# A change to a kernel

A Trainium2 kernel in raw Bass. Each change is traced through the code before it is run; then its result is given, and at the end why.

## The inputs

From the reference program:

~~~python
D_MODEL = 1024
BATCH = 1
SEQ = 256
DEPTH = 2
CHUNK = 64
Q_BLOCK = 128
N_MIXERS = 2
ATTN_HEADS = 8
ATTN_HEAD_DIM = D_MODEL // (2 * ATTN_HEADS)
ALIBI_MAX_BIAS = 8.0
MLSTM_INNER = 2 * D_MODEL
MLSTM_HEADS = 4
MLSTM_HEAD_DIM = MLSTM_INNER // MLSTM_HEADS
MLSTM_CONV = 4
QKV_BLOCK = 4
FFN_DENSE = ((8 * D_MODEL // 3 + 127) // 128) * 128
N_EXPERTS = 8
TOP_K = 2
FFN_EXPERT = 7 * D_MODEL // 2
N_ATTN_LAYERS = (DEPTH + 1) // 2
N_MLSTM_LAYERS = DEPTH // 2
NORM_EPS = 1e-6
kernel_name = 'hybrid_diffattn_mlstm_moe_trunk'
_drawn_inputs = setup_inputs
def setup_inputs(seed: int = 0) -> dict:
    key = jax.random.key(seed)
    ks = jax.random.split(key, 32)
    f32 = jnp.float32
    D, NA, NM = D_MODEL, N_ATTN_LAYERS, N_MLSTM_LAYERS
    DI, NH, DA = MLSTM_INNER, MLSTM_HEADS, ATTN_HEAD_DIM
    G = DI // QKV_BLOCK
    def nrm(k, shape, scale):
        return jax.random.normal(k, shape, f32) * scale
    b_gate = jnp.concatenate([nrm(ks[19], (NM, NH), 0.1),
                              jnp.linspace(3.0, 6.0, NH, dtype=f32)[None, :] + nrm(ks[20], (NM, NH), 0.1)], axis=-1)
    return {
        'x': nrm(ks[0], (BATCH, SEQ, D), 1.0),
        'c': nrm(ks[1], (BATCH, D), 1.0),
        'mod_w': nrm(ks[2], (DEPTH, D, 6 * D), D ** -0.5),
        'mod_b': nrm(ks[3], (DEPTH, 6 * D), 0.02),
        'norm_g': 1.0 + nrm(ks[4], (DEPTH, 4, D), 0.05),
        'attn_w_in': nrm(ks[5], (NA, D, 3 * D), D ** -0.5),
        'attn_w_out': nrm(ks[6], (NA, D, D), D ** -0.5),
        'attn_lambda': nrm(ks[7], (NA, 4, DA), 0.1),
        'attn_subln': 1.0 + nrm(ks[8], (NA, 2 * DA), 0.05),
        'ffn_w_gate': nrm(ks[9], (NA, D, FFN_DENSE), D ** -0.5),
        'ffn_w_up': nrm(ks[10], (NA, D, FFN_DENSE), D ** -0.5),
        'ffn_w_down': nrm(ks[11], (NA, FFN_DENSE, D), FFN_DENSE ** -0.5),
        'mlstm_w_in': nrm(ks[12], (NM, D, 2 * DI), D ** -0.5),
        'mlstm_conv_w': nrm(ks[13], (NM, MLSTM_CONV, DI), MLSTM_CONV ** -0.5),
        'mlstm_conv_b': nrm(ks[14], (NM, DI), 0.02),
        'mlstm_w_q': nrm(ks[15], (NM, G, QKV_BLOCK, QKV_BLOCK), QKV_BLOCK ** -0.5),
        'mlstm_w_k': nrm(ks[16], (NM, G, QKV_BLOCK, QKV_BLOCK), QKV_BLOCK ** -0.5),
        'mlstm_w_v': nrm(ks[17], (NM, G, QKV_BLOCK, QKV_BLOCK), QKV_BLOCK ** -0.5),
        'mlstm_w_gate': nrm(ks[18], (NM, 3 * DI, 2 * NH), (3 * DI) ** -0.5),
        'mlstm_b_gate': b_gate,
        'mlstm_skip': 1.0 + nrm(ks[21], (NM, DI), 0.05),
        'mlstm_norm': 1.0 + nrm(ks[22], (NM, DI), 0.05),
        'mlstm_w_out': nrm(ks[23], (NM, DI, D), DI ** -0.5),
        'moe_w_router': nrm(ks[24], (NM, D, N_EXPERTS), D ** -0.5),
        'moe_b_router': nrm(ks[25], (NM, N_EXPERTS), 0.01),
        'moe_w_gate': nrm(ks[26], (NM, N_EXPERTS, D, FFN_EXPERT), D ** -0.5),
        'moe_w_up': nrm(ks[27], (NM, N_EXPERTS, D, FFN_EXPERT), D ** -0.5),
        'moe_w_down': nrm(ks[28], (NM, N_EXPERTS, FFN_EXPERT, D), FFN_EXPERT ** -0.5),
    }
def setup_inputs(seed=0):
    import zlib
    import numpy as np
    out = dict(_drawn_inputs(seed))
    spreads = {}
    factors = {}
    for name, (base, spread) in spreads.items():
        noise = np.random.default_rng([zlib.crc32(name.encode()), seed]).standard_normal(out[name].shape)
        drawn = base * np.exp(spread * noise) if base else spread * noise
        out[name] = __import__('jax').numpy.asarray(drawn.astype(out[name].dtype))
    for name, factor in factors.items():
        out[name] = (out[name] * factor).astype(out[name].dtype)
    return out
~~~

## The kernel

This version passes the check below. Parts that the changes do not touch are left out, as marked.

~~~python
from collections import namedtuple
from contextlib import ExitStack
from functools import partial
import concourse.bass as bass
from concourse import mybir
ALU = mybir.AluOpType
ACT = mybir.ActivationFunctionType
F32 = mybir.dt.float32
I32 = mybir.dt.int32
U32 = mybir.dt.uint32
AX_X = mybir.AxisListType.X
P = 128
D = 1024
KT = D // P
S = 256
TT = S // P
# ... lines 17 to 24 left out
E = 8
FE = 7 * D // 2
# ... lines 27 to 35 left out
SLOTS = 7
SLOT = 4096
WC = 512
DK = SLOT // D
DOWN_CHUNKS = [2, 2, 2, 4, 4, 4, 4]
UB = 4
# ... lines 42 to 59 left out
PLAN = chunk_plan()
# ... lines 61 to 75 left out
EJ = FE // WC
FIRST = E - 1
RANKS = [0] + [(i + 1) // 2 if i % 2 else E - i // 2 for i in range(1, E)]
STEP = WC // P
WIDTHS = [P // 2] + list(range(P, S + 1, 16))
COARSE = [P // 2, P, P + P // 2, S]
HALF = P // 2
THIRD = RANKS.index(3)
GROUPS = [[RANKS.index(r) for r in places] for places in ([1, 3, 5, 7], [2, 4, 6])]
WIDE_WIDTHS = list(range(P, S + 1, 16))
# ... lines 86 to 107 stand in the diff
    for s in range(n + 2):
        if s < n:
            order += [(s, 0), (s, 1)]
        if s >= 2:
            order.append((s - 2, 2))
    return order
CAPS = [[min(S, (2 * S // RANKS[p] + 15) // 16 * 16) for p in places] for places in GROUPS]
ANY_BASE = [0, len(GROUPS[0])]
ANY_UNIT = [0, len(UNITS[0])]
# ... lines 117 to 124 left out
def trunk(nc, a, out):
    with ExitStack() as ctx:
        def sb(name, shape, dt=F32):
            return ctx.enter_context(nc.sbuf_tensor(name, shape, dt))
        def sem(name):
            return ctx.enter_context(nc.semaphore(name))
# ... lines 131 to 136 left out
        ident = sb("ident", [P, P])
# ... lines 138 to 141 left out
        slot_iota = sb("slot_iota", [P, S])
# ... lines 143 to 146 left out
        modc = sb("modc", [P, 2, 48])
        mul_c = sb("mul_c", [P, 4, KT])
# ... lines 149 to 194 left out
        arena = sb("arena", [P, 17712])
        at = [0]
        def area(n, first=None):
            if first is not None:
                at[0] = first
            at[0] += n
            assert at[0] <= 17712, at[0]
            return arena[:, at[0] - n:at[0]]
        xn = area(2048, 0).rearrange("p (t d) -> p t d", t=TT)
# ... lines 204 to 238 left out
        y_sum = area(TT * D).rearrange("p (t d) -> p t d", t=TT)
        logits_T = y_sum[:, 0, 0:S]
        scat_sel = area(2 * TT * S)
        scat = scat_sel[:, 0:TT * S].rearrange("p (t s) -> p t s", t=TT)
        sel = scat_sel[:, TT * S:2 * TT * S].rearrange("p (t s) -> p t s", t=TT)
        selw = area(TT * S).rearrange("p (t s) -> p t s", t=TT)
        pairs = area(2 * E * E).rearrange("p (b i e) -> p b i e", b=2, i=E)
# ... lines 246 to 255 stand in the diff
        yn = area(3 * WC).rearrange("p (i n) -> p i n", i=3)
        scat_w = area(TT * S).rearrange("p (t s) -> p t s", t=TT)
        scat_n = area(3 * S).rearrange("p (i s) -> p i s", i=3)
        assert at[0] <= 13312
        xa = area(KT * 624, 2048).rearrange("p (k s) -> p k s", k=KT)
        ya = area(KT * 624).rearrange("p (k s) -> p k s", k=KT)
        eha = [area(STEP * S).rearrange("p (k s) -> p k s", k=STEP), scat_sel.rearrange("p (k s) -> p k s", k=STEP)]
        assert at[0] <= 13312
        any_flat = xa.rearrange("p k s -> p (k s)")
        any_yw = any_flat[:, 0:TT * D].rearrange("p (t d) -> p t d", t=TT)
# ... lines 266 to 272 stand in the diff
        sel_g = scratch[:, 0:TT * 448].rearrange("p (t s) -> p t s", t=TT)
        ps = ctx.enter_context(nc.psum_tensor("ps", [P, 8, 512], F32))
        cA, cB, cC = 0, P, 2 * P
        conv_w = lambda j, t: vecs[:, cA + j * IT + t:cA + j * IT + t + 1]
        conv_b = lambda t: vecs[:, cA + 64 + t:cA + 65 + t]
        skip = lambda t: vecs[:, cA + 80 + t:cA + 81 + t]
# ... lines 279 to 353 left out
        spread = sem("spread")
# ... lines 355 to 357 left out
        group_sel = sem("group_sel")
        group_gathered = sem("group_gathered")
        group_x = sem("group_x")
        group_selw = sem("group_selw")
        group_turned = sem("group_turned")
        group_scat = sem("group_scat")
        filled = sem("filled")
        silued = sem("silued")
        mulled = sem("mulled")
        turned = sem("turned")
# ... lines 368 to 376 stand in the diff
        any_gathered = sem("any_gathered")
        any_x = sem("any_x")
        any_full = sem("any_full")
        any_silu = sem("any_silu")
        any_hidden = sem("any_hidden")
        any_down = sem("any_down")
        any_added = sem("any_added")
# ... lines 384 to 390 left out
        quarters_spread = sem("quarters_spread")
# ... lines 392 to 413 left out
        order = {(m, f): i for i, (m, f, n, r) in enumerate(PLAN)}
# ... lines 415 to 455 left out
        def sp_program(sp):
# ... lines 457 to 467 left out
            for i, (m, f, n, r) in enumerate(PLAN):
                if i >= SLOTS:
                    sp.wait_ge(*read_by[i - SLOTS])
                dst = slot_down(i % SLOTS, n) if m in ("attn_out", "down", "mlstm_out") else slot_up(i % SLOTS, n)
                sp.dma_start(dst, weights(m, f, n)).then_inc(landed[i % SLOTS], 16)
# ... lines 473 to 476 left out
            for g, places in enumerate(GROUPS):
                members = [sp.value_load(order_e[0:1, p:p + 1], min_val=0, max_val=E - 1) for p in places]
# ... lines 479 to 560 left out
        def act_program(act):
# ... lines 562 to 566 left out
            def squares_x(n, t):
# ... lines 568 to 571 left out
                act.activation(xn[:, t], x[:, t], ACT.Square, accum_out=sq_sum[:, t:t + 1]).then_inc(sq_ready, 1)
            def normed_x(t, powers):
                act.wait_ge(rstd_ready, powers)
                act.activation(xn[:, t], x[:, t], ACT.Copy, scale=rstd[:, t:t + 1]).then_inc(xn_ready, 1)
            def squares_y(n, t):
# ... lines 577 to 580 left out
                act.activation(xn[:, t], y_banks(t), ACT.Square, accum_out=sq_sum[:, t:t + 1]).then_inc(sq_ready, 1)
# ... lines 582 to 595 left out
            act.activation(cond[:, :, 31], c_cols, ACT.Silu).then_inc(cond_ready, 1)
# ... lines 597 to 604 left out
            act.activation(w_router[:, :, 0:E], ps[:, 5, 384:384 + E * KT].rearrange("p (n k) -> p k n", n=E), ACT.Copy).then_inc(tables_ready, 1)
# ... lines 606 to 616 left out
            def move_aT(h):
# ... lines 618 to 620 left out
                act.activation(aT[:, h % 2], ps[:, 4 + h % 2, 0:384], ACT.Copy).then_inc(aT_ready, 1)
# ... lines 622 to 638 left out
            for ft in range(FT):
                act.wait_ge(u_full, u + ft + 1)
                act.activation(hid[:, ft, :], ps[:, (u + ft) % UB, 0:S], ACT.Silu).then_inc(silu_ready, 1)
# ... lines 642 to 650 left out
            for h in range(MH):
# ... lines 652 to 657 left out
                act.activation(z_in(h), z_in(h), ACT.Silu).then_inc(silu_ready, 1)
# ... lines 659 to 663 left out
            act.nop().then_inc(silu_moe, 2)
            act.nop().then_inc(turn_free, 2)
            def expert(e, width):
                tiles, sw = shape_of(width)
                act.wait_ge(scat_full, e + 1)
                act.activation(scat[:, 0:tiles, :],
                               ps[:, 4, 0:tiles * S].rearrange("p (t s) -> p t s", t=tiles), ACT.Copy).then_inc(scat_ready, 1)
                if tiles == 1:
                    for j in range(EJ + 1):
                        if j < EJ:
# ... lines 674 to 676 left out
                            act.activation(hx[0:width, j % 2, 0:WC], ps[0:width, 2 * (j % 2)], ACT.Silu).then_inc(silu_moe, STEP)
                        if j:
                            m = j - 1
                            act.wait_ge(turn_full, step_count(e, m))
                            act.activation(eh[:, STEP * m:STEP * j, 0:width],
                                           ps[:, 6 + m % 2].rearrange("p (c s) -> p c s", c=STEP)[:, :, 0:width],
                                           ACT.Copy).then_inc(turn_free, STEP)
                else:
                    for ft in range(ET):
                        act.wait_ge(step_full, ft_count(e, ft))
                        act.activation(eh[:, ft, 0:width], ps[:, ft % UB, 0:width], ACT.Silu).then_inc(silu_moe, 1)
                    act.nop().then_inc(turn_free, ET)
# ... lines 689 to 694 left out
                ins.then_inc(ye_ready, 1)
            def group(g, slim):
                units = UNITS[g]
                n = len(units)
                columns = lambda u: S if slim and u.member >= SLIM_FROM[g] else WC
                def hidden(u):
# ... lines 701 to 710 stand in the diff
                            act.wait_ge(turned, u.turn - 1)
                        act.activation(hn[0:HALF, u.turn % 2, 0:columns(u)], ps[0:HALF, u.fill % UB, 0:columns(u)],
                                       ACT.Silu).then_inc(silued, 1)
                def turned_hidden(u):
                    act.wait_ge(turned, u.turn + 1)
                    earlier = [v for v in units if not v.wide and v.turn == u.turn - 2]
                    for v in earlier:
                        act.wait_ge(down_full, v.down + v.downs)
# ... lines 719 to 725 stand in the diff
                        act.wait_ge(group_turned, g + 1)
                        act.activation(scat_w, ps[:, 4].rearrange("p (t s) -> p t s", t=TT), ACT.Copy)
                        narrow = len(GROUPS[g]) - 1
                        act.activation(scat_n[:, 0:2], ps[:, 5].rearrange("p (i s) -> p i s", i=2), ACT.Copy)\
# ... lines 730 to 740 stand in the diff
                    v = ANY_UNIT[g] + s
                    for ft in range(STEP):
                        act.wait_ge(any_full, STEP * v + ft + 1)
                        if ft == 0 and s >= 2:
                            act.wait_ge(any_down, STEP * (v - 1))
                        act.activation(eha[v % 2][:, ft], ps[:, ft, 0:S], ACT.Silu).then_inc(any_silu, 1)
                for i, cap in enumerate(CAPS[g]):
                    m = ANY_BASE[g] + i
                    tiles, sw = shape_of(cap)
                    act.wait_ge(any_turned, m + 1)
                    act.activation(any_scat[:, 0:tiles], ps[:, 4, 0:tiles * S].rearrange("p (t s) -> p t s", t=tiles),
                                   ACT.Copy).then_inc(any_scattered, 1)
# ... lines 753 to 763 left out
            for t in range(TT):
                act.wait_ge(moe_done, t + 1)
                act.activation(xn[:, t], y_sum[:, t], ACT.Square, accum_out=sq_sum[:, t:t + 1]).then_inc(sq_ready, 1)
# ... lines 767 to 779 left out
        def decide(eng, loaded, choice):
# ... lines 781 to 783 left out
            def compare(choice, label):
                place, options = choice
                later = []
# ... lines 787 to 808 left out
        def pe_program(pe):
            u = Count()
            reads = Count()
            def bank():
                n = u.next()
                if n > UB:
                    pe.wait_ge(u_free, n - UB)
# ... lines 816 to 850 left out
            def mod_turn(n):
                pe.wait_ge(mod_rows_ready, n)
                pe.transpose(ps[:, 6, 0:P], mod_rows, ident[:]).then_inc(mod_turned, 1)
            def transposes(src, ready, before):
                fills = [bank() for _ in range(KT // 2)]
# ... lines 856 to 870 left out
            def project(matrix, chunks, lhs, free, between=None):
                pe.wait_ge(t_free, free)
                last = chunks[-1][0] + chunks[-1][1] - 1
# ... lines 874 to 947 left out
            def turn(h):
# ... lines 949 to 995 left out
            first = 0
# ... lines 997 to 1135 left out
            def expert(e, width):
                tiles, sw = shape_of(width)
# ... lines 1138 to 1151 left out
                def step(j):
# ... lines 1153 to 1167 left out
                    ins.then_inc(step_full, STEP)
                def turn(j, chunks_read):
# ... lines 1170 to 1176 left out
                    ins.then_inc(turn_full, STEP)
                def hidden_tile(ft):
# ... lines 1179 to 1182 left out
                    if ft >= UB:
                        pe.wait_ge(hx_ready, ft_count(e, ft - UB))
                    for half in range(2):
                        w = slot_up((2 * j + half) % SLOTS)
                        dst = ps[:, ft % UB, half * S:half * S + width]
# ... lines 1188 to 1194 left out
                def down(j):
# ... lines 1196 to 1220 left out
                else:
                    for ft in range(ET):
                        hidden_tile(ft)
                    pe.nop().then_inc(turn_full, ET)
# ... lines 1225 to 1235 left out
                ins.then_inc(spread, 1)
            pe.nop().then_inc(step_full, 2)
            pe.nop().then_inc(turn_full, 2)
            pe.wait_ge(counts_ready, 1)
            def group(g, w, slim):
                units = UNITS[g]
# ... lines 1242 to 1248 stand in the diff
                    c = GROUP_CHUNK[g][(s, part)]
                    pe.wait_ge(landed[c % SLOTS], 16 * (PRE_USES + c // SLOTS + 1))
                    return slot_up(c % SLOTS) if part < 2 else slot_down(c % SLOTS)
                def free_owed(ins):
# ... lines 1253 to 1271 stand in the diff
                    if g:
                        pe.wait_ge(group_added, g)
                    else:
                        pe.wait_ge(y_added, 1)
                    for st in range(TT):
                        for t in range(TT):
                            ins = pe.transpose(ps[:, 4, st * S + t * P:st * S + (t + 1) * P],
                                               selw_w[:, t, st * P:(st + 1) * P], ident[:])
                            if st == t == 0:
                                free_owed(ins)
                    for i in range(narrow):
                        for t in range(TT):
                            ins = pe.transpose(ps[:, 5 + i // 2, (i % 2) * S + t * P:(i % 2) * S + (t + 1) * P],
                                               selw_n[:, t, i], ident[:])
                    ins.then_inc(group_turned, 1)
# ... lines 1287 to 1294 stand in the diff
                            for ft in range(STEP):
                                if half == 0 and u.fill + ft >= UB:
# ... lines 1297 to 1303 stand in the diff
                                if half:
                                    ins.then_inc(filled, 1)
                            owed[0] += 1
                        return
                    wg, wu = arrived(s, 0), arrived(s, 1)
                    first = HALF * (u.member - 1)
                    if u.fill >= UB:
                        pe.wait_ge(mulled, u.fill - UB + 1)
# ... lines 1312 to 1326 left out
                    ins.then_inc(filled, 1)
                    owed[0] += 2
                def turn(s):
                    u = units[s]
                    pe.wait_ge(mulled, u.fill + 1)
                    if u.turn >= 2:
                        pe.wait_ge(copied, u.turn - 1)
                    if s >= 2:
                        pe.wait_ge(added, units[s - 2].down + units[s - 2].downs)
# ... lines 1336 to 1342 left out
                def down(s):
                    u = units[s]
                    wd = arrived(s, 2)
                    if u.down:
                        pe.wait_ge(added, u.down)
                    if u.wide:
                        pe.wait_ge(mulled, u.fill + u.fills)
                        for b in down_banks(g, s):
                            if b >= 2:
                                pe.wait_ge(copied, units[s + 1].turn + (1 if b == down_banks(g, s)[-1] else 0))
                            for half in range(2):
# ... lines 1354 to 1360 stand in the diff
                    elif is_slim(u):
                        pe.wait_ge(copied, u.turn + 1)
                        for k in range(STEP):
                            first = k % 2 * HALF + k // 2 * QUARTER
                            for q in range(4):
                                ins = pe.matmul(ps[QUARTER * q:QUARTER * (q + 1), 4 + u.turn % 2, 0:S],
# ... lines 1367 to 1371 left out
                    else:
                        pe.wait_ge(copied, u.turn + 1)
                        for k in range(STEP):
                            for half in range(2):
                                ins = pe.matmul(ps[half * HALF:(half + 1) * HALF, 4 + u.turn % 2], ehn[:, u.turn % 2, k],
                                                wd[:, k, half * 512:(half + 1) * 512], start=(k == 0), stop=(k == STEP - 1))
                                if k == half == 0:
# ... lines 1379 to 1431 stand in the diff
                    if s == 0:
# ... lines 1433 to 1444 stand in the diff
                offset = [sum(CAPS[g][:i]) for i in range(len(CAPS[g]))]
                base = ANY_UNIT[g]
                owed = [0]
                def arrived(s, part):
                    c = GROUP_CHUNK[g][(s, part)]
                    pe.wait_ge(landed[c % SLOTS], 16 * (PRE_USES + c // SLOTS + 1))
                    return slot_up(c % SLOTS) if part < 2 else slot_down(c % SLOTS)
                def free_owed(ins):
                    if owed[0]:
                        ins.then_inc(freed, owed[0])
                        owed[0] = 0
                def gather(i):
                    m = ANY_BASE[g] + i
                    pe.wait_ge(any_sel, m + 1)
                    for k in range(KT):
                        if KT * m + k >= UB:
                            pe.wait_ge(any_x, KT * m + k - UB + 1)
                        for t in range(TT):
                            ins = pe.matmul(ps[:, k % UB, 0:CAPS[g][i]], xn[:, t, k * P:(k + 1) * P], sel_a[:, t, 0:CAPS[g][i]],
                                            start=(t == 0), stop=(t == TT - 1))
                        ins.then_inc(any_gathered, 1)
                def step(s):
                    i = units[s].member
                    w = CAPS[g][i]
                    weights_in = [arrived(s, 0), arrived(s, 1)]
                    if s == 0:
                        pe.wait_ge(any_x, KT * (ANY_BASE[g] + len(CAPS[g])))
                    for ft in range(STEP):
                        if s:
                            pe.wait_ge(any_hidden, STEP * (base + s - 1) + ft + 1)
# ... lines 1475 to 1482 left out
                def down(s):
                    w = CAPS[g][units[s].member]
                    wd = arrived(s, 2)
                    pe.wait_ge(any_hidden, STEP * (base + s + 1))
                    for b in range(UB):
                        if s:
                            pe.wait_ge(any_added, UB * (base + s - 1) + b + 1)
# ... lines 1490 to 1498 left out
                def spread_member(i):
                    m = ANY_BASE[g] + i
                    tiles, sw = shape_of(CAPS[g][i])
# ... lines 1502 to 1511 left out
                    for st in range(tiles):
                        for dt in range(KT):
                            first = offset[i] + st * P
# ... lines 1515 to 1541 left out
        def dve_program(dve):
# ... lines 1543 to 1569 left out
            def modulation(n, first, last):
# ... lines 1571 to 1576 left out
                dve.tensor_tensor(c(modc), turned, c(mod_b), ALU.add).then_inc(t_free, 1)
# ... lines 1578 to 1580 left out
            def variance(t):
                dve.wait_ge(sq_ready, sums.next())
                dve.tensor_scalar(var[:, t:t + 1], sq_sum[:, t:t + 1], 1.0 / D, EPS, ALU.mult, ALU.add).then_inc(var_ready, 1)
# ... lines 1584 to 1748 left out
            def conv_pair(p):
                tiles = range(2 * p, 2 * p + 2)
# ... lines 1751 to 1880 left out
            index, picks, weights_in = rt[:, :, 5], rt[:, :, 8:10], rt[:, :, 10:12]
# ... lines 1882 to 1945 left out
            dve.wait_ge(counts_ready, 1)
            def pick_group(g):
                for i, p in enumerate(GROUPS[g]):
                    which = dve.value_load(order_e[0:1, p:p + 1], min_val=0, max_val=E - 1)
                    ins = dve.tensor_copy(picked[:, g, i], per_e[:, bass.ds(which, 1), :].rearrange("p a n -> p (a n)"))
                ins.then_inc(group_picked, 1)
# ... lines 1952 to 1963 stand in the diff
                for t in range(TT):
                    for i in range(1, len(GROUPS[g])):
                        copies = 4 if slim and i >= SLIM_FROM[g] else 2
                        dve.tensor_scalar(selw_n[:, t, i - 1].rearrange("p (c s) -> p c s", c=copies),
                                          slot_iota[:, 0:P // copies].unsqueeze(1).broadcast_to([P, copies, P // copies]),
                                          picked[:, g, i, t:t + 1], picked[:, g, i, 4 + t:5 + t], ALU.is_equal, ALU.mult)
# ... lines 1970 to 1981 stand in the diff
                dve.wait_ge(sq_ready, sums.n + t + 1)
                dve.tensor_scalar(var[:, t:t + 1], sq_sum[:, t:t + 1], 1.0 / D, EPS, ALU.mult, ALU.add).then_inc(var_ready, 1)
            def group(g, slim):
# ... lines 1985 to 2000 stand in the diff
                        dve.tensor_tensor(h, h, ps[HALF:P, u.fill % UB, 0:columns(u)], ALU.mult).then_inc(mulled, 1)
# ... lines 2002 to 2008 stand in the diff
                    for i, b in enumerate(down_banks(g, s) if u.wide else [u.turn % 2]):
                        dve.wait_ge(down_full, u.down + i + 1)
                        y = ytw[:, b * 512:(b + 1) * 512] if u.wide else yn[:, u.member - 1, 0:columns(u)]
                        part = ps[:, 4 + b] if u.wide else ps[:, 4 + b, 0:columns(u)]
                        if u.round:
# ... lines 2014 to 2033 stand in the diff
                        r = slice(c * 512, (c + 1) * 512)
                        ins = dve.tensor_tensor(y_sum[:, t, r], y_sum[:, t, r], ps[:, 4 + 2 * t + c], ALU.add)
                    if g:
                        ins.then_inc(moe_done, 1)
                        gated_sum(t)
                if g == 0:
                    ins.then_inc(group_added, 1)
            def any_group(g):
                units = UNITS[g]
                n = len(units)
                offset = [sum(CAPS[g][:i]) for i in range(len(CAPS[g]))]
                base = ANY_UNIT[g]
                if g:
                    pick_group(g)
                for i, w in enumerate(CAPS[g]):
# ... lines 2049 to 2053 left out
                    for k in range(KT):
                        dve.wait_ge(any_gathered, KT * m + k + 1)
                        dve.tensor_scalar(xa[:, k, offset[i]:offset[i] + w], ps[:, k % UB, 0:w], mul_c[:, 3, k:k + 1],
                                          modc[:, 1, 24 + k:25 + k], ALU.mult, ALU.add).then_inc(any_x, 1)
                def sums(s):
                    u = units[s]
# ... lines 2060 to 2066 stand in the diff
                        part = ps[:, 4 + b].rearrange("p (h s) -> p h s", h=2)[:, :, 0:CAPS[g][i]]
                        if u.round:
                            dve.tensor_tensor(dst, dst, part, ALU.add).then_inc(any_added, 1)
                        else:
                            dve.tensor_copy(dst, part).then_inc(any_added, 1)
                for s in range(n + 2):
# ... lines 2073 to 2096 left out
                if g:
                    dve.wait_ge(any_summed, ANY_BASE[1] + len(CAPS[1]))
                    dve.nop().then_inc(moe_done, TT)
                    for t in range(TT):
                        gated_sum(t)
            def expert(e, width):
                tiles, sw = shape_of(width)
                if tiles == 2:
                    first_gathered(P, width - P)
                if tiles == 1:
                    for j in range(EJ):
                        dve.wait_ge(silu_moe, step_count(e, j))
                        dve.tensor_tensor(hx[0:width, j % 2, 0:WC], hx[0:width, j % 2, 0:WC],
                                          ps[second_half(width), 2 * (j % 2) + 1], ALU.mult).then_inc(hx_ready, STEP)
# ... lines 2111 to 2120 left out
                else:
                    dve.nop().then_inc(half_ready, 1)
                dve.wait_ge(spread, e + 1)
# ... lines 2124 to 2179 left out
~~~

## The check

Each version is built for the chip and then run in the instruction-level simulator with its race detector on. The run must end, and the outputs must be finite and agree with the reference within bounds. A version can fail by a data race, a semaphore race, a deadlock, NaN or inf, wrong values, a read of memory that it has not written, or a refusal by the build. The simulator fills memory that was never written with NaN and refuses most reads of bytes that still belong to an earlier tile.

## Change 1, to the kernel above

~~~diff
--- before.py
+++ after.py
@@ -86,22 +86,47 @@
 QUARTER = P // 4
 SLIM_FROM = [2, 1]
 SLIM_PLACES = [places[first] for places, first in zip(GROUPS, SLIM_FROM)]
+WIDE_AFTER = [[1, 4, 6, 9, 11, 14, 16], [1, 3, 5, 6, 8, 10, 11]]
+BASE = HALF * 3
 Unit = namedtuple("Unit", "member round wide fill fills turn down downs")
+Extra = namedtuple("Extra", "kind at half fill")
 def plan_groups():
     fill = turn = down = 0
-    plans = []
-    for places in GROUPS:
-        units = []
-        for r in range(EJ):
-            for i in [1, 0] + list(range(2, len(places))):
+    plans, extras = [], []
+    for g, places in enumerate(GROUPS):
+        narrow = [(i, r) for r in range(EJ) for i in range(1, len(places))]
+        order = []
+        for count, unit in enumerate(narrow):
+            order += [(0, r) for r, after in enumerate(WIDE_AFTER[g]) if after == count] + [unit]
+        wide_end = order.index((0, EJ - 1)) + 2
+        later = {wide_end + 1: [("turn", st, half) for st in range(TT) for half in range(2)]}
+        for t in range(TT):
+            later[wide_end + 2 + t] = [("spread", t, half) for half in range(2)]
+        if g == 0:
+            later[len(order)] = [("gather", k, 0) for k in range(KT // 2)]
+            later[len(order) + 1] = [("gather", k, 0) for k in range(KT // 2, KT)] + [("near", i, 0) for i in range(KT // 2)]
+        units, more = [], {}
+        for s in range(len(order) + 2):
+            if s < len(order):
+                i, r = order[s]
                 wide = i == 0
                 units.append(Unit(i, r, wide, fill, STEP if wide else 1, turn, down, STEP if wide else 1))
                 fill += units[-1].fills
                 down += units[-1].downs
                 turn += 0 if wide else 1
+            more[s] = []
+            for kind, at, half in later.get(s, []):
+                more[s].append(Extra(kind, at, half, fill))
+                fill += 1
         plans.append(units)
-    return plans
-UNITS = plan_groups()
+        extras.append(more)
+    return plans, extras
+UNITS, EXTRAS = plan_groups()
+def extra_fills(g, kind):
+    return [x.fill for s in sorted(EXTRAS[g]) for x in EXTRAS[g][s] if x.kind == kind]
+def round_ahead(g, s):
+    u = UNITS[g][s]
+    return [i for i, v in enumerate(UNITS[g]) if v.member == u.member and v.round == u.round - 1][0]
 def group_order(g):
     n = len(UNITS[g])
     order = []
@@ -246,10 +271,11 @@
         keys = area(E)
         ranks = area(E)
         placed = area(2 * E).rearrange("p (b e) -> p b e", b=2)
+        yw = sb("yw", [P, TT, D])
         bn6 = sb("bn6", [P, TT, 6])
         picked = sb("picked", [P, 2, 4, 6])
         xq = area(KT * 448, 2048).rearrange("p (k s) -> p k s", k=KT)
-        ehw = area(STEP * S).rearrange("p (k s) -> p k s", k=STEP)
+        ehw = [area(STEP * S).rearrange("p (k s) -> p k s", k=STEP), scat_sel.rearrange("p (k s) -> p k s", k=STEP)]
         hn = area(2 * WC).rearrange("p (b n) -> p b n", b=2)
         ehn = area(2 * STEP * HALF).rearrange("p (b k s) -> p b k s", b=2, k=STEP)
         ytw = area(KT * S)
@@ -266,7 +292,6 @@
         any_selw = any_flat[:, TT * D:TT * D + TT * S].rearrange("p (t s) -> p t s", t=TT)
         any_scat = any_flat[:, TT * D + TT * S:TT * D + 2 * TT * S].rearrange("p (t s) -> p t s", t=TT)
         sel_a = scratch[:, 0:TT * S].rearrange("p (t s) -> p t s", t=TT)
-        yw = arena[:, 2048 + KT * 448:2048 + KT * 448 + TT * D].rearrange("p (t d) -> p t d", t=TT)
         last_gated = [scratch, arena[:, 2048:2048 + D]]
         selw_w = ytw[:, 0:TT * S].rearrange("p (t s) -> p t s", t=TT)
         selw_n = ytw[:, TT * S:TT * S + TT * 3 * P].rearrange("p (t i s) -> p t i s", t=TT, i=3)
@@ -368,9 +393,6 @@
         copied = sem("copied")
         down_full = sem("down_full")
         added = sem("added")
-        y_turned = sem("y_turned")
-        yw_act = sem("yw_act")
-        yw_dve = sem("yw_dve")
         group_spread = sem("group_spread")
         group_added = sem("group_added")
         any_sel = sem("any_sel")
@@ -701,10 +723,10 @@
                     if u.wide:
                         for ft in range(STEP):
                             act.wait_ge(filled, u.fill + ft + 1)
-                            if ft == 0 and u.round:
-                                last = [v for v in units if v.wide][u.round - 1]
+                            if ft == 0 and u.round >= 2:
+                                last = [v for v in units if v.wide][u.round - 2]
                                 act.wait_ge(down_full, last.down + last.downs)
-                            act.activation(ehw[:, ft], ps[:, (u.fill + ft) % UB, 0:S], ACT.Silu).then_inc(silued, 1)
+                            act.activation(ehw[u.round % 2][:, ft], ps[:, (u.fill + ft) % UB, 0:S], ACT.Silu).then_inc(silued, 1)
                     else:
                         act.wait_ge(filled, u.fill + 1)
                         if u.turn >= 2:
@@ -719,7 +741,13 @@
                     size = columns(u) // 2
                     act.activation(ehn[:, u.turn % 2].rearrange("p k s -> p (k s)")[:, 0:size], ps[:, 6 + u.turn % 2, 0:size],
                                    ACT.Copy).then_inc(copied, 1)
-                for s in range(n + 1):
+                def extra(x):
+                    if x.kind == "turn":
+                        act.wait_ge(filled, x.fill + 1)
+                        act.activation(yw[:, x.at, x.half * 512:(x.half + 1) * 512], ps[:, x.fill % UB], ACT.Copy).then_inc(silued, 1)
+                    else:
+                        act.nop().then_inc(silued, 1)
+                for s in range(n + 2):
                     if s < n:
                         hidden(units[s])
                     if s == 0:
@@ -730,11 +758,10 @@
                             .then_inc(group_scat, 1 if narrow > 2 else 2)
                         if narrow > 2:
                             act.activation(scat_n[:, 2], ps[:, 6, 0:S], ACT.Copy).then_inc(group_scat, 1)
-                    if s and not units[s - 1].wide:
+                    if 1 <= s <= n and not units[s - 1].wide:
                         turned_hidden(units[s - 1])
-                for st in range(TT):
-                    act.wait_ge(y_turned, 4 * g + 2 * st + 1)
-                    act.activation(yw[:, st, 0:512], ps[:, 2 * st], ACT.Copy).then_inc(yw_act, 1)
+                    for x in EXTRAS[g][s]:
+                        extra(x)
             def any_group(g):
                 units = UNITS[g]
                 for s, u in enumerate(units):
@@ -1242,7 +1269,6 @@
                 n = len(units)
                 is_slim = lambda u: slim and u.member >= SLIM_FROM[g]
                 narrow = len(GROUPS[g]) - 1
-                base = HALF * narrow
                 tiles, sw = shape_of(w)
                 owed = [0]
                 def arrived(s, part):
@@ -1253,19 +1279,15 @@
                     if owed[0]:
                         ins.then_inc(freed, owed[0])
                         owed[0] = 0
-                def gather(of):
-                    pe.wait_ge(group_sel, of + 1)
-                    if of:
-                        pe.wait_ge(mulled, units[-1].fill + units[-1].fills)
-                    cols = HALF * (len(GROUPS[1]) - 1) + S if of else base + w
+                def gather():
+                    pe.wait_ge(group_sel, 1)
+                    cols = BASE + w
                     for k in range(KT):
                         if k >= UB:
-                            pe.wait_ge(group_x, KT * of + k - UB + 1)
+                            pe.wait_ge(group_x, k - UB + 1)
                         for t in range(TT):
                             ins = pe.matmul(ps[:, k % UB, 0:cols], xn[:, t, k * P:(k + 1) * P], sel_g[:, t, 0:cols],
                                             start=(t == 0), stop=(t == TT - 1))
-                            if k == t == 0:
-                                free_owed(ins)
                         ins.then_inc(group_gathered, 1)
                 def turn_selections():
                     pe.wait_ge(group_selw, g + 1)
@@ -1287,8 +1309,10 @@
                 def step(s):
                     u = units[s]
                     def gathered(k):
-                        if s == 0:
-                            pe.wait_ge(group_x, KT * g + max(k, u.fill % UB + UB) + 1)
+                        if s == 0 and g == 0:
+                            pe.wait_ge(group_x, max(k, u.fill % UB + UB) + 1)
+                        elif s == k == 0:
+                            pe.wait_ge(mulled, extra_fills(0, "near")[-1] + 1)
                     if u.wide:
                         for half in range(2):
                             weights_in = arrived(s, half)
@@ -1297,7 +1321,7 @@
                                     pe.wait_ge(mulled, u.fill + ft - UB + 1)
                                 dst = ps[:, (u.fill + ft) % UB, half * S:half * S + w]
                                 for k in range(KT):
-                                    ins = pe.matmul(dst, weights_in[:, k, ft * P:(ft + 1) * P], xq[:, k, base:base + w],
+                                    ins = pe.matmul(dst, weights_in[:, k, ft * P:(ft + 1) * P], xq[:, k, BASE:BASE + w],
                                                     start=(k == 0), stop=(k == KT - 1))
                                     if ft == k == 0:
                                         free_owed(ins)
@@ -1354,7 +1378,7 @@
                                 dt = 2 * b + half
                                 for k in range(STEP):
                                     ins = pe.matmul(ps[:, 4 + b, half * S:half * S + w], wd[:, k, dt * P:(dt + 1) * P],
-                                                    ehw[:, k, 0:w], start=(k == 0), stop=(k == STEP - 1))
+                                                    ehw[u.round % 2][:, k, 0:w], start=(k == 0), stop=(k == STEP - 1))
                                     if dt == k == 0:
                                         free_owed(ins)
                             ins.then_inc(down_full, 1)
@@ -1379,53 +1403,74 @@
                                     free_owed(ins)
                         ins.then_inc(down_full, 1)
                     owed[0] += 1
-                def turn_wide_output():
-                    pe.wait_ge(mulled, units[-1].fill + units[-1].fills)
-                    pe.wait_ge(group_x, KT * 2)
-                    last = [v for v in units if v.wide][-1]
-                    pe.wait_ge(added, last.down + last.downs)
-                    for st in range(tiles):
-                        for dt in range(KT):
-                            b = 2 * st + dt // 4
-                            ins = pe.transpose(ps[:, b, (dt % 4) * P:(dt % 4 + 1) * P],
-                                               ytw[:, dt * S + st * P:dt * S + (st + 1) * P], ident[:])
-                            if st == dt == 0:
+                def extra(x):
+                    b = ps[:, x.fill % UB]
+                    pe.wait_ge(mulled, x.fill - UB + 1)
+                    if x.kind == "turn":
+                        last = [v for v in units if v.wide][-1]
+                        pe.wait_ge(added, last.down + last.downs)
+                        for i in range(4):
+                            dt = 4 * x.half + i
+                            ins = pe.transpose(b[:, i * P:(i + 1) * P], ytw[:, dt * S + x.at * P:dt * S + (x.at + 1) * P], ident[:])
+                            if i == 0:
                                 free_owed(ins)
-                            if dt % 4 == 3:
-                                ins.then_inc(y_turned, 3 if tiles == 1 and dt == KT - 1 else 1)
-                def spread_outputs():
+                    elif x.kind == "spread":
+                        pe.wait_ge(silued, extra_fills(g, "turn")[-1] + 1)
+                        for st in range(tiles):
+                            ins = pe.matmul(b, scat_w[:, st, x.at * P:(x.at + 1) * P], yw[:, st, x.half * 512:(x.half + 1) * 512],
+                                            start=(st == 0), stop=(st == tiles - 1))
+                            if st < tiles - 1:
+                                free_owed(ins)
+                    elif x.kind == "gather":
+                        pe.wait_ge(group_sel, 2)
+                        for t in range(TT):
+                            ins = pe.matmul(b[:, 0:S], xn[:, t, x.at * P:(x.at + 1) * P], sel_g[:, t, BASE:BASE + S],
+                                            start=(t == 0), stop=(t == TT - 1))
+                            if t == 0:
+                                free_owed(ins)
+                    else:
+                        for j in range(2):
+                            k = 2 * x.at + j
+                            for t in range(TT):
+                                ins = pe.matmul(b[:, j * S:j * S + 2 * HALF], xn[:, t, k * P:(k + 1) * P], sel_g[:, t, 0:2 * HALF],
+                                                start=(t == 0), stop=(t == TT - 1))
+                                if j == t == 0:
+                                    free_owed(ins)
+                    ins.then_inc(filled, 1)
+                def spread_narrow():
                     pe.wait_ge(added, units[-1].down + units[-1].downs)
                     first_slim = SLIM_FROM[g] - 1 if slim else narrow
-                    for i in range(first_slim):
-                        for t in range(TT):
+                    for t in range(TT):
+                        for i in range(first_slim):
                             for half in range(2):
                                 r = slice(half * HALF, (half + 1) * HALF)
                                 ins = pe.matmul(ps[:, 4 + 2 * t + half], scat_n[r, i, t * P:(t + 1) * P], yn[r, i],
-                                                start=(i == 0), stop=False)
+                                                start=(i == 0), stop=(i == narrow - 1))
+                                if t == i == half == 0:
+                                    free_owed(ins)
+                        if not slim:
+                            ins.then_inc(group_spread, 1)
                     if slim:
                         for phase in range(2):
                             if phase:
                                 ins.then_inc(quarters_spread, 1)
                                 pe.wait_ge(quarters_spread, g + 1)
-                            for i in range(first_slim, narrow):
-                                for t in range(TT):
+                            for t in range(TT):
+                                for i in range(first_slim, narrow):
                                     for half in range(2):
                                         q = 2 * half + phase
                                         r = slice(q * QUARTER, (q + 1) * QUARTER)
                                         ins = pe.matmul(ps[:, 4 + 2 * t + half, phase * S:(phase + 1) * S],
-                                                        scat_n[r, i, t * P:(t + 1) * P], yn[r, i, 0:S], start=(i == phase == 0), stop=False)
+                                                        scat_n[r, i, t * P:(t + 1) * P], yn[r, i, 0:S], start=(i == phase == 0),
+                                                        stop=(phase == 1 and i == narrow - 1))
+                                        if first_slim == phase == t == half == 0 and i == 0:
+                                            free_owed(ins)
+                                if phase:
+                                    ins.then_inc(group_spread, 1)
                     else:
-                        ins.then_inc(quarters_spread, 1)
-                    pe.wait_ge(yw_act, 2 * (g + 1))
-                    pe.wait_ge(yw_dve, 2 * (g + 1))
-                    for t in range(TT):
-                        for half in range(2):
-                            for st in range(tiles):
-                                ins = pe.matmul(ps[:, 4 + 2 * t + half], scat_w[:, st, t * P:(t + 1) * P],
-                                                yw[:, st, half * 512:(half + 1) * 512], start=False, stop=(st == tiles - 1))
-                        ins.then_inc(group_spread, 1)
+                        pe.nop().then_inc(quarters_spread, 1)
                 if g == 0:
-                    gather(0)
+                    gather()
                 for s in range(n + 2):
                     if s < n:
                         step(s)
@@ -1433,12 +1478,11 @@
                         turn_selections()
                     if 1 <= s <= n and not units[s - 1].wide:
                         turn(s - 1)
+                    for x in EXTRAS[g][s]:
+                        extra(x)
                     if s >= 2:
                         down(s - 2)
-                    if s == n and g == 0:
-                        gather(1)
-                turn_wide_output()
-                spread_outputs()
+                spread_narrow()
             def any_group(g):
                 units = UNITS[g]
                 n = len(units)
@@ -1952,12 +1996,11 @@
                 dve.wait_ge(group_picked, g + 1)
             def select_group(g):
                 pick_group(g)
-                base = HALF * (len(GROUPS[g]) - 1)
                 for t in range(TT):
                     for i in range(1, len(GROUPS[g])):
                         dve.tensor_scalar(sel_g[:, t, HALF * (i - 1):HALF * i], slot_iota[:, 0:HALF], picked[:, g, i, t:t + 1],
                                           picked[:, g, i, 2 + t:3 + t], ALU.is_equal, ALU.mult)
-                    ins = dve.tensor_scalar(sel_g[:, t, base:base + S], slot_iota[:], picked[:, g, 0, t:t + 1],
+                    ins = dve.tensor_scalar(sel_g[:, t, BASE:BASE + S], slot_iota[:], picked[:, g, 0, t:t + 1],
                                             picked[:, g, 0, 2 + t:3 + t], ALU.is_equal, ALU.mult)
                 ins.then_inc(group_sel, 1)
             def weigh_group(g, slim):
@@ -1970,12 +2013,13 @@
                     ins = dve.tensor_scalar(selw_w[:, t], slot_iota[:], picked[:, g, 0, t:t + 1],
                                             picked[:, g, 0, 4 + t:5 + t], ALU.is_equal, ALU.mult)
                 ins.then_inc(group_selw, 1)
-            def gathered(g):
-                cols = HALF * (len(GROUPS[g]) - 1) + S
+            def modulate(k, first, size, part):
+                return dve.tensor_scalar(xq[:, k, first:first + size], part, mul_c[:, 3, k:k + 1], modc[:, 1, 24 + k:25 + k],
+                                         ALU.mult, ALU.add)
+            def gathered():
                 for k in range(KT):
-                    dve.wait_ge(group_gathered, KT * g + k + 1)
-                    dve.tensor_scalar(xq[:, k, 0:cols], ps[:, k % UB, 0:cols], mul_c[:, 3, k:k + 1], modc[:, 1, 24 + k:25 + k],
-                                      ALU.mult, ALU.add).then_inc(group_x, 1)
+                    dve.wait_ge(group_gathered, k + 1)
+                    modulate(k, 0, BASE + S, ps[:, k % UB, 0:BASE + S]).then_inc(group_x, 1)
             def gated_sum(t):
                 dve.wait_ge(moe_done, t + 1)
                 dve.tensor_tensor(last_gated[t], y_sum[:, t], gate_bc, ALU.mult)
@@ -1985,16 +2029,15 @@
                 units = UNITS[g]
                 n = len(units)
                 columns = lambda u: S if slim and u.member >= SLIM_FROM[g] else WC
-                members = len(GROUPS[g])
                 if g == 0:
-                    gathered(0)
+                    gathered()
                 weigh_group(g, slim)
                 def products(u):
                     if u.wide:
                         for ft in range(STEP):
                             dve.wait_ge(silued, u.fill + ft + 1)
-                            dve.tensor_tensor(ehw[:, ft], ehw[:, ft], ps[:, (u.fill + ft) % UB, S:2 * S], ALU.mult)\
-                                .then_inc(mulled, 1)
+                            h = ehw[u.round % 2][:, ft]
+                            dve.tensor_tensor(h, h, ps[:, (u.fill + ft) % UB, S:2 * S], ALU.mult).then_inc(mulled, 1)
                     else:
                         dve.wait_ge(silued, u.fill + 1)
                         h = hn[0:HALF, u.turn % 2, 0:columns(u)]
@@ -2002,7 +2045,7 @@
                 def sums(s):
                     u = units[s]
                     if u.round:
-                        last = units[s - members]
+                        last = units[round_ahead(g, s)]
                         dve.wait_ge(added, last.down + last.downs)
                     elif u.wide:
                         dve.wait_ge(group_turned, g + 1)
@@ -2014,20 +2057,34 @@
                             dve.tensor_tensor(y, y, part, ALU.add).then_inc(added, 1)
                         else:
                             dve.tensor_copy(y, part).then_inc(added, 1)
+                def extra(x):
+                    b = ps[:, x.fill % UB]
+                    if x.kind == "turn":
+                        dve.wait_ge(silued, x.fill + 1)
+                        ins = dve.nop()
+                    else:
+                        dve.wait_ge(filled, x.fill + 1)
+                        if x.kind == "spread":
+                            y = y_sum[:, x.at, x.half * 512:(x.half + 1) * 512]
+                            ins = dve.tensor_tensor(y, y, b, ALU.add)
+                        elif x.kind == "gather":
+                            ins = modulate(x.at, BASE, S, b[:, 0:S])
+                        else:
+                            for j in range(2):
+                                ins = modulate(2 * x.at + j, 0, 2 * HALF, b[:, j * S:j * S + 2 * HALF])
+                    ins.then_inc(mulled, 1)
+                if g:
+                    dve.wait_ge(group_added, g)
                 for s in range(n + 2):
                     if s < n:
                         products(units[s])
+                    for x in EXTRAS[g][s]:
+                        extra(x)
                     if s >= 2:
                         sums(s - 2)
                     if s == 4 and g == 0:
                         select_group(1)
-                    if s == n and g == 0:
-                        gathered(1)
-                for st in range(TT):
-                    dve.wait_ge(y_turned, 4 * g + 2 * st + 2)
-                    dve.tensor_copy(yw[:, st, 512:1024], ps[:, 2 * st + 1]).then_inc(yw_dve, 1)
-                if g:
-                    dve.wait_ge(group_added, g)
+                dve.wait_ge(mulled, extra_fills(g, "spread")[-1] + 1)
                 for t in range(TT):
                     dve.wait_ge(group_spread, TT * g + t + 1)
                     for c in range(2):
@@ -2060,7 +2117,7 @@
                     i = u.member
                     y = ya[:, :, offset[i]:offset[i] + CAPS[g][i]]
                     if u.round:
-                        dve.wait_ge(any_added, UB * (base + s - len(CAPS[g]) + 1))
+                        dve.wait_ge(any_added, UB * (base + round_ahead(g, s) + 1))
                     for b in range(UB):
                         dve.wait_ge(any_down, UB * (base + s) + b + 1)
                         dst = y[:, 2 * b:2 * b + 2]
~~~

### Trace

1. The hunks, in order.
- Planner: `WIDE_AFTER`, `BASE = 192`, `Extra`, a new unit order, extra fills for banks 0..3, `round_ahead`.
- Buffers: `yw` becomes its own [128, 2, 1024] tensor, the old arena `yw` goes, and `ehw` becomes two buffers, the second on `scat_sel`.
- Semaphores: `y_turned`, `yw_act`, `yw_dve` removed.
- ACT: `ehw[u.round % 2]`, `extra`, loop to n + 2, yw copies moved.
- PE: `gather()` only for group 0; `gathered(k)`; `BASE` columns; `extra`; `spread_narrow`.
- DVE: `BASE` in the selection, `modulate`, `extra`, `round_ahead` in `sums`, a `group_added` wait moved, a `mulled` wait before the tail.
- `any_group`: `round_ahead` in the `any_added` wait.

2. Plan for g = 0. There are 21 narrow units. Wide units follow narrow counts 1, 4, 6, 9, 11, 14, 16, so they stand at indices 1, 5, 8, 12, 15, 19, 22, and n = 28. `wide_end` = 24. Extras: s=25 four turns, s=26 and 27 two spreads each, s=28 gathers 0..3, s=29 gathers 4..7 and near 0..3. For g = 1: 14 narrow, wide at 1, 4, 7, 9, 12, 15, 17, n = 21, `wide_end` = 19, turns at 20, spreads at 21 and 22. The loops end at s = n + 1, which is 29 and 22, so no extra is dropped. Group 0 takes 49 unit fills and 20 extra fills, so group 1 starts at fill 69.

3. Do `filled`, `silued` and `mulled` stay equal to the fill number? The planner numbers units[s] and then the extras of s. PE runs step(s), then extras; ACT runs hidden(s), then extras; DVE runs products(s), then extras. Each extra gives one increment on each of the three: PE `ins.then_inc(filled, 1)`, ACT a copy or `act.nop()`, DVE `ins.then_inc(mulled, 1)`. The totals agree.

4. Are banks 0..3 reused safely? `pe.wait_ge(mulled, x.fill - UB + 1)` covers fill x.fill - 4, the previous user. For a turn the reader is ACT, and DVE does `dve.wait_ge(silued, x.fill + 1)` before its nop. The step after the turns (s=26) has fill f+5, with f the fill of unit 25. It waits for mulled f+2, which needs ACT's first turn copy. Closed by count.

5. The nops deserve care. At s=26 ACT issues the hidden activation, the turned copy, and then two `act.nop().then_inc(silued, 1)` with no wait. The Trainium skill's PSUM page says a nop is a sequencer instruction whose increment may fire while earlier engine work is in flight. DVE's products(26) waits on `silued`, so an early nop could stand in for the activation. The nop stands behind the copy, whose `turned` wait follows the PE's step(26), but nothing waits for the activation itself. Likewise the DVE turn nop can add to `mulled` while the product of unit 25 runs. Whether the simulator lets a nop overtake engine work cannot be read from the code. The printed code has nop increments elsewhere (`turn_free`, `turn_full`), but they do not settle it. This stays a possible race.

6. Does anything deadlock? At s=25 PE's turn waits for `added` of wide unit 22. down(22) is at PE iteration 24 and sums(22) at DVE iteration 24, both earlier. In g=1, down(17) is at 19 and the turns at 20. The fourth turn needs mulled f+1, which is products(25), issued by DVE before its extras. ACT's turned_hidden(24) needs turn(24), which PE issues before its extras. The spread extra waits for `silued` of the last turn, one iteration earlier. No cycle.

7. Wide down waits on `units[s + 1].turn`. Every wide unit is followed by a narrow one (22 by 23, 17 by 18), and turn(s+1) is issued before down(s). The turn that follows waits for `added` of units two back. `down_banks` is in lines left out. All downs also wait `added` ≥ u.down, which serializes banks 4..7.

8. `ehw[1]` is `scat_sel`, 2*2*256 = 1024 floats against 4*256 = 1024. Its old readers are the first expert's PE matmuls, and ACT's wide write waits for `filled` from later PE matmuls; matmuls complete in program order. From round 2 ACT waits for `down_full` of round r-2, which used the same buffer. For g = 1, rounds 0 and 1 write after `filled` from PE work behind all group 0 downs. Closed.

9. xq for group 1. Gather extras write columns 192..447, last read by wide unit 22; near extras write 0..127, last read by narrow steps up to 26. DVE waits for `filled` of the extra, behind those reads. Group 1 narrow members read 0..63 and 64..127, wide reads `BASE`. The first step waits for `mulled` of the last near fill plus 1, covering gathers too. sel_g for group 1 is written at s=4, and PE waits for `group_sel` 2; columns 128..191 are stale but read by no group 1 matmul. In near, the second `start` clears bits, not the finished first half.

10. yw has rows for both st even when tiles == 1. The transpose then reads stale `ytw` columns. DVE copied whole banks there, so those bytes are written. The spread matmul takes only st < tiles, so stale values do not reach y_sum. scat_w is written by ACT ahead of the yw copies on a strict FIFO. Group 1's rewrite of it waits for `group_turned` 2, which PE gives after spread_narrow(0).

11. y_sum. DVE's spread extras add in place; the tail waits for `mulled` of the last spread fill plus 1. Group 1 waits for `group_added` 1 first. The first expert's copies into `y_sum` precede `y_added`, then `group_turned`, which the first wide sums wait for. Closed. `ytw` is overwritten by weigh_group(1) after the same tail wait, hence after PE's transposes.

12. `freed`. Each extra attaches owed increments to a first matmul and `filled` to the last. With tiles == 1 the spread frees nothing, and owed passes to the next down. spread_narrow frees the last down: plain at t=i=half=0; slim g=0 has first_slim = 1, so the plain loop runs; slim g=1 has first_slim = 0 and the inner condition holds. No instruction receives two increments here: the `quarters_spread` one in the plain path sits on a nop.

13. Spread accumulation. Banks 4+2t+half start at i=0 and stop at narrow-1. In slim, phase 1 writes columns 256..511 with start False after phase 0 or the plain loop cleared the bank's bits, and the `quarters_spread` wait separates row tiles 0 and 1. `group_spread` per t matches DVE's TT*g + t + 1. DVE reads banks 4 and 5 while PE writes 6 and 7.

14. `sums` uses the real earlier index: unit 3 in g=0 is (3,0), unit 4 is (1,1), whose predecessor is index 0. The any path becomes UB*(base + index + 1), the right count for the new order. `yw` adds 8192 bytes per partition; the total cannot be formed from the printed lines.

15. Weighing. Counts, banks, buffers and waits all agree. What remains is the nop increment of step 5, a possible semaphore race, and the unseen SBUF total. The riskiest new access is ACT and DVE writing `ehw[1]` over `scat_sel`, closed by `filled` and by the `down_full` wait of round r-2. The forecast is a pass, with the semaphore race as the leading alternative.

Verdict before the run: it passes the check (chance of passing: 71 in 100).

### Result

The version failed with a semaphore race.

~~~text
SemaphoreRace: PE (I-40663) waits for semaphore $188 mulled >= 47, which can be met by DVE (I-79070) (incremented it to 47) and also by DVE (I-79072) (incremented it to 48): on hardware the wait may pass after either.
~~~

## Trying a fix

Step 5 found this. PE waits for `mulled >= 47`, the product of unit 25 at fill 46. DVE I-79070 is that product; I-79072 is the first turn's `dve.nop()`, raising to 48. Each nop, ACT's `silued` ones too, needs a wait for its predecessor's increment.

~~~diff
--- before.py
+++ after.py
@@ -747,4 +747,5 @@
                         act.activation(yw[:, x.at, x.half * 512:(x.half + 1) * 512], ps[:, x.fill % UB], ACT.Copy).then_inc(silued, 1)
                     else:
+                        act.wait_ge(silued, x.fill)
                         act.nop().then_inc(silued, 1)
                 for s in range(n + 2):
@@ -2062,4 +2063,5 @@
                     if x.kind == "turn":
                         dve.wait_ge(silued, x.fill + 1)
+                        dve.wait_ge(mulled, x.fill)
                         ins = dve.nop()
                     else:
~~~

Exactly `x.fill` increments of each semaphore precede extra x on its own engine, so both waits are met by work already issued and add no cycle. Each nop then increments after its predecessors have completed, and the counts stay unchanged. No buffer grows. The remaining risk is a second race that this one hid, in the new `ehw[1]`, the extras or `spread_narrow`; the orderings recounted there hold, so a pass is likely. Chance of passing: 83 in 100.

The patched version passed the check.

The run confirms the DVE repair in the simulator; the patched version was not run on a chip. The patch cures the fault and keeps the whole change. It gives up some overlap: ACT and DVE hold later instructions at a nop until their earlier increment has landed. ACT's `act.wait_ge(silued, x.fill)` mends the same form, but no run tested that hunk alone, so its need rests on the rule for nops and not on a run. The printed lines show no further place to mend.

## Why change 1 failed

The Trainium skill's PSUM page gives the rule: a nop's increment waits only for earlier instructions to be dispatched, so it may land while the product still runs. Before the change, the printed increments of `mulled` and `silued` all sat on compute instructions, which DVE and ACT take in strict FIFO order.

In PE's order the first wait for `mulled >= 47` is that of the fourth turn extra, at fill 50. PE may then write bank 2 while DVE reads it there, which that page calls a PSUM collision. On hardware that could give wrong data or an error.

The trace in hindsight. Step 5 found the mechanism, down to "the DVE turn nop can add to `mulled` while the product of unit 25 runs", then left it open as "a possible race", on the ground that the simulator's treatment of a nop "cannot be read from the code". The rule it cited was enough. Step 6 had such a wait: "The fourth turn needs mulled f+1, which is products(25)". It assumed that only the product could supply that count.

Step 4 is wrong in "Closed by count": `x.fill - UB + 1` covers the previous user of the bank only if no later increment can supply the value, and for the fourth turn the first nop can. Its f+2 case does hold: `mulled` cannot reach that count without the first nop, which waits for `silued` from ACT's first turn copy. Step 15's "Counts, banks, buffers and waits all agree" is false for the same reason.

The first suspicion of step 5, ACT's `act.nop().then_inc(silued, 1)` behind a silu activation, has the same form; the message does not name it. The patched version keeps both nops and makes each wait for the increments before it. The total of 69 fills for group 0 in step 2 holds on recount.

To carry over. When a change adds a nop that increments a semaphore which compute instructions on the same engine also increment, list every wait whose value the nop or a still running predecessor could supply. Treat such a pair as a race unless something orders the nop after the predecessor's completion, or after the wait itself.
